# A change to a kernel

A Trainium2 kernel in raw Bass. Each change is traced through the code before it is run; then its result is given, and at the end why.

## The inputs

From the reference program:

~~~python
D_MODEL = 1024
BATCH = 1
SEQ = 512
DEPTH = 1
CHUNK = 64
POOL_WINDOWS = (2, 4, 8, 16)
POOL_GROUPS = len(POOL_WINDOWS)
D_POOL = D_MODEL // 2
POOL_GC = D_POOL // POOL_GROUPS
RWKV_HEAD = 64
D_RWKV = D_MODEL
RWKV_HEADS = D_RWKV // RWKV_HEAD
D_DECAY_LORA = 64
D_AAA_LORA = 64
D_GATE_LORA = 160
D_FF = 4 * D_MODEL
N_BRANCH = 2
D_SHIFTED = 3 * D_RWKV + D_DECAY_LORA + D_AAA_LORA + D_GATE_LORA
D_IN = D_POOL + D_SHIFTED + N_BRANCH * D_MODEL
SHIFT_SPLITS = (D_RWKV, 2 * D_RWKV, 3 * D_RWKV, 3 * D_RWKV + D_DECAY_LORA,
                3 * D_RWKV + D_DECAY_LORA + D_AAA_LORA)
ALPHA = (2 * DEPTH) ** 0.25
BETA = (8 * DEPTH) ** -0.25
LN_EPS = 1e-5
GN_EPS = 64e-5
kernel_name = "hybrid_pool_rwkv7_adaln_deepnorm"
_drawn_inputs = setup_inputs
def setup_inputs(seed: int = 0) -> dict:
    key = jax.random.key(seed)
    ks = jax.random.split(key, 28)
    L = DEPTH
    def nrm(k, shape, scale):
        return jax.random.normal(k, shape, jnp.float32) * scale
    return {
        "x": nrm(ks[0], (BATCH, SEQ, D_MODEL), 1.0),
        "c": nrm(ks[1], (BATCH, D_MODEL), 1.0),
        "w_ada": nrm(ks[2], (L, D_MODEL, 6 * D_MODEL), 0.5 * D_MODEL ** -0.5),
        "b_ada": nrm(ks[3], (L, 6 * D_MODEL), 0.02),
        "w_in": nrm(ks[4], (L, D_MODEL, D_IN), D_MODEL ** -0.5),
        "mu_shift": jax.random.uniform(ks[5], (L, D_SHIFTED), jnp.float32),
        "pool_mix": nrm(ks[6], (L, POOL_GROUPS, POOL_GC, POOL_GC), POOL_GC ** -0.5),
        "pool_scale": 1.0 + nrm(ks[7], (L, D_POOL), 0.1),
        "w_pool_up": nrm(ks[8], (L, D_POOL, D_MODEL), D_POOL ** -0.5),
        "w0": jax.random.uniform(ks[9], (L, D_RWKV), jnp.float32, -4.0, 1.0),
        "w_decay_up": nrm(ks[10], (L, D_DECAY_LORA, D_RWKV), 0.5 * D_DECAY_LORA ** -0.5),
        "a0": nrm(ks[11], (L, D_RWKV), 0.5),
        "w_aaa_up": nrm(ks[12], (L, D_AAA_LORA, D_RWKV), 0.5 * D_AAA_LORA ** -0.5),
        "w_gate_up": nrm(ks[13], (L, D_GATE_LORA, D_RWKV), D_GATE_LORA ** -0.5),
        "k_k": 0.85 + nrm(ks[14], (L, D_RWKV), 0.05),
        "k_a": 1.0 + nrm(ks[15], (L, D_RWKV), 0.05),
        "r_k": nrm(ks[16], (L, RWKV_HEADS, RWKV_HEAD), 0.1),
        "gn_g": 1.0 + nrm(ks[17], (L, D_RWKV), 0.05),
        "gn_b": nrm(ks[18], (L, D_RWKV), 0.02),
        "w_rwkv_up": nrm(ks[19], (L, D_RWKV, D_MODEL), D_RWKV ** -0.5),
        "w_out": nrm(ks[20], (L, D_MODEL, D_MODEL), BETA * D_MODEL ** -0.5),
        "ln1_g": 1.0 + nrm(ks[21], (L, D_MODEL), 0.05),
        "ln1_b": nrm(ks[22], (L, D_MODEL), 0.02),
        "w_ff1": nrm(ks[23], (L, D_MODEL, D_FF), D_MODEL ** -0.5),
        "w_ff2": nrm(ks[24], (L, D_FF, D_MODEL), BETA * D_FF ** -0.5),
        "ln2_g": 1.0 + nrm(ks[25], (L, D_MODEL), 0.05),
        "ln2_b": nrm(ks[26], (L, D_MODEL), 0.02),
    }
def setup_inputs(seed=0):
    import zlib
    import numpy as np
    out = dict(_drawn_inputs(seed))
    spreads = {}
    factors = {'w_decay_up': 5.059,
     'k_k': 8.0,
     'k_a': 5.424,
     'gn_g': 7.825,
     'gn_b': 28.394,
     'ln1_b': 2.713,
     'ln2_b': 2.806,
     'pool_scale': 3.348}
    for name, (base, spread) in spreads.items():
        noise = np.random.default_rng([zlib.crc32(name.encode()), seed]).standard_normal(out[name].shape)
        drawn = base * np.exp(spread * noise) if base else spread * noise
        out[name] = __import__('jax').numpy.asarray(drawn.astype(out[name].dtype))
    for name, factor in factors.items():
        out[name] = (out[name] * factor).astype(out[name].dtype)
    return out
~~~

## The kernel

This version passes the check below. Parts that the changes do not touch are left out, as marked.

~~~python
import itertools
from contextlib import ExitStack
import concourse.bass as bass
from concourse import mybir
P = 128
ALU = mybir.AluOpType
ACT = mybir.ActivationFunctionType
AX_X = mybir.AxisListType.X
F32 = mybir.dt.float32
F32R = mybir.dt.float32r
def build(nc, x, c, w_ada, b_ada, w_in, mu_shift, pool_mix, pool_scale, w_pool_up, w0, w_decay_up, a0,
          w_aaa_up, w_gate_up, k_k, k_a, r_k, gn_g, gn_b, w_rwkv_up, w_out, ln1_g, ln1_b, w_ff1, w_ff2,
          ln2_g, ln2_b, out):
    S, D = x.shape[1], x.shape[2]
    KT = D // P
# ... lines 16 to 36 left out
    with ctx:
# ... lines 38 to 43 left out
        def sem(name):
            if name not in sems:
                sems[name] = ctx.enter_context(nc.semaphore(name))
            return sems[name]
# ... lines 48 to 52 left out
        h2_hi, = same_place(("h2_hi", [P, KT, S], F32R))
        y = sb("y", [P, KT, S])
        RING = 2
        w_raw = [sb(f"w_raw{s}", [P, KT, P]) for s in range(RING)]
        w_hi = [sb(f"w_hi{s}", [P, KT, P], F32R) for s in range(RING)]
        w_lo = [sb(f"w_lo{s}", [P, KT, P], F32R) for s in range(RING)]
# ... lines 59 to 114 left out
        h2_lo, = same_place(("h2_lo", [P, KT, S], F32R))
# ... lines 116 to 129 left out
        a_hi, a_lo, a_sum = same_place(("a_hi", [P, 7, 2, S // 2], F32R), ("a_lo", [P, 7, 2, S // 2], F32R), ("a_sum", [P, 4, S // 2], F32))
# ... lines 131 to 133 left out
        b_low = [ctx.enter_context(nc.psum_tensor(f"bank{b}", [P, 512], F32)) for b in range(2)]
        pset = [ctx.enter_context(nc.psum_tensor(f"set{s}", [P, 2, 512], F32)) for s in range(3)]
        bank = [b_low[0][:, :], b_low[1][:, :]] + [pset[b // 2][:, b % 2, :] for b in range(6)]
# ... lines 137 to 203 left out
        def wait_made(eng, name, it):
            eng.wait_ge(sem("made"), made_at[name, it])
        def wait_kept(eng, name, it):
            if name in BY_ACT:
                eng.wait_ge(sem("act_kept"), len(BY_ACT) * it + BY_ACT.index(name) + 1)
            else:
                eng.wait_ge(sem("dve_kept"), len(BY_DVE) * it + BY_DVE.index(name) + 1)
        def wait_set_free(eng, name, it):
# ... lines 212 to 217 left out
            if prev == "O":
                eng.wait_ge(sem("o_taken"), of)
            elif prev == "yT":
                eng.wait_ge(sem("y_turned"), 2 * of)
            elif prev == "gate":
                eng.wait_ge(sem("y_ready"), of)
            elif prev == "bonus":
                eng.wait_ge(sem("bonus_taken"), of + 1)
            elif prev == "mod":
                eng.wait_ge(sem("mod2"), of)
            elif prev[:4] == "lora":
                eng.wait_ge(sem("lora_taken"), 2 * (2 * (of + 1) + int(prev[4]) + 1))
            elif prev[:4] == "norm":
                eng.wait_ge(sem("norm_taken"), 2 * (of + 1) + int(prev[4]) + 1)
            elif prev[:3] == "inv":
                eng.wait_ge(sem("inverse_taken"), 2 * (of + 1) + int(prev[3]) + 1)
            else:
                wait_kept(eng, prev, of)
                if prev[:2] == "BR":
                    wait_kept(eng, "LT" + prev[2], of)
                if prev in ("A2T", "A4T", "K"):
                    wait_kept(eng, {"A2T": "A2I", "A4T": "A4I", "K": "KI"}[prev], of)
# ... lines 240 to 264 left out
        FORMS = ("B11", "B21", "T2", "T1", "T3", "B22", "T4")
        NFORM = len(FORMS)
# ... lines 267 to 273 left out
        K_FF = len(srcs)
        DFF = w_ff1.shape[2]
        NU = DFF // (4 * P)
        PER = 4 + NFORM
        K_FORM = K_FF + 4
        srcs += [w_cols(w_ff1, m * P) for m in range(4)] + [None] * NFORM
        SLOT = (2, 0, 1, 3, 2, 0, 1, 3, 2, 0, 1)
# ... lines 281 to 300 left out
        before, seen = [], {}
# ... lines 302 to 312 left out
        ADA_USED = (4, 8, 10, 11, 13, 14, 16, 26)
        def ada_tile(kt):
            return flat_blocks(c1) if kt in (2, 4, 6) else y[:, KT - 2:KT, :].rearrange("p g t -> p (g t)")
        ADA_COUNT = (1, 2, 1, 3, 2, 4, 3, 5)
        def ada_before(kt):
            return (0, 1, 1, 2, 3, 4, 5, 6)[kt]
# ... lines 319 to 346 left out
        for g, at in enumerate(((2, 3), (4, 5, 7), (8, 9, 10, 11), (12, 13, 14, 15, 16))):
            for step, s in enumerate(at):
# ... lines 349 to 357 left out
        def raw_part(k):
            return cut_to(k, w_raw[raw_of[k]])
        def part_of(k, buf):
            return cut_to(k, buf[slot_of(k)])
        def two_by(tile):
            return tile[:, :, :].rearrange("p k n -> p (k n)").rearrange("p (i f) -> p i f", i=2)
        def load_chunk(sp, k):
            if raw_before[k] is not None:
                sp.wait_ge(sem("lo_ready"), raw_before[k] + 1)
            if raw_of[k] == 7:
                sp.wait_ge(sem("w_used"), K_PU[KT - 1] + 1)
            sp.dma_start(raw_part(k), srcs[k]).then_inc(sem(f"w_in{raw_of[k]}"), 16)
        LAST_FORM = dict(B11="T2", B12="T3", B21="T4", B22="B22")
        def load_out(sp, o):
            z, at = o // 4, o % 4
            if o >= 3:
                sp.wait_ge(sem("lo_ready"), K_OUT + o - 3 + 1)
            src = w_out[0, 2 * P * at:2 * P * (at + 1), z * S:(z + 1) * S].rearrange("(i p) f -> p i f", p=P)
            sp.dma_start(two_by(w_raw[3 + o % 3]), src).then_inc(sem(f"w_in{3 + o % 3}"), 16)
        def load_quarter(sp, u, name):
            raw, i, z = QUARTERS[name]
            if u:
                wait_low(sp, 4 + FORMS.index(LAST_FORM[name]), u - 1)
                if name == "B11":
                    sp.wait_ge(sem("summed_late"), u)
            elif name == "B22":
                sp.wait_ge(sem("w_used"), K_PU[KT - 1] + 1)
            else:
                sp.wait_ge(sem("lo_ready"), K_OUT + {"B11": 6, "B12": 7, "B21": 5}[name] + 1)
            src = w_ff2[0, (4 * u + 2 * i) * P:(4 * u + 2 * i + 2) * P, z * S:(z + 1) * S].rearrange("(i p) f -> p i f", p=P)
            sp.dma_start(two_by(w_raw[raw]), src).then_inc(sem(f"w_in{raw}"), 16)
        PRODUCTS = ((0, 4), (2, 0), (5, 4), (4, 6), (1, 4), (6, 6), (3, 4))
        OPENS = (True, True, False, True, False, False, False)
        FREED_BY = (6, None, 0, 5, 2, 3, 4)
        READ_INTO = ((0, 0), (0, 0), (0, 1), (2, 1), (2, 1), (0, 1), (2, 0))
# ... lines 393 to 398 stand in the diff
            for q in range(2):
                if n >= 1:
                    wait_made(sp, f"lora{q}", n - 2)
                cols = slice((2 * n + q) * P, (2 * n + q + 1) * P)
                sp.dma_start(lup[0:DW, q, 0, :], w_decay_up[0, :, cols]).then_inc(sem("lup_in"), 16)
                sp.dma_start(lup[DW:P, q, 0, :], w_aaa_up[0, :, cols]).then_inc(sem("lup_in"), 16)
        def gup_next(sp, n):
            if n >= 1:
                wait_made(sp, "gate", n)
            for q in range(2):
                cols = slice((2 * n + q) * P, (2 * n + q + 1) * P)
                sp.dma_start(lup[:, q, 1, :], w_gate_up[0, 0:P, cols]).then_inc(sem("gup_in"), 16)
                sp.dma_start(lup[DG1 * q:DG1 * (q + 1), q, 2, :], w_gate_up[0, P:DG, cols]).then_inc(sem("gup_in"), 16)
        LO_BY_DVE = (2, 3, 4, 5, 6)
        BACK = ((0, 0, 2), (0, 1, 0), (1, 1, 2), (1, 0, 6))
# ... lines 414 to 427 stand in the diff
                name = name or step
                seen[name] = seen.get(name, 0) + 1
                ins.then_inc(sem(name), 1)
                eng.wait_ge(sem(name), q * per[name] + (base[name] + seen[name]))
            return link
        def rounds_done(counts, per, rounds):
            for name, n in per.items():
                counts[name] = counts.get(name, 0) + n * rounds
        @block.sync
        def _(sp):
            for q in range(2 * KT):
                sec, kt = (1, 0)[q // KT], q % KT
                if q >= NADA:
                    sp.wait_ge(sem("ada_used"), q - NADA + 1)
                sp.dma_start(ada[q % NADA][:, :], w_ada[0, kt * P:(kt + 1) * P, sec * D:(sec + 1) * D]).then_inc(sem(f"ada_in{q % NADA}"), 16)
# ... lines 443 to 476 left out
            for m in (2, 0):
                load_chunk(sp, K_FF + m)
            load_out(sp, 6)
            load_chunk(sp, K_FF + 1)
            load_out(sp, 7)
            load_chunk(sp, K_FF + 3)
            load_quarter(sp, 0, "B22")
            sp.wait_ge(sem("pu_taken"), KT)
            for at, src in enumerate((ln2_g, ln2_b)):
# ... lines 486 to 499 left out
        def _(pool):
            counts = {}
            def link(ins, name=None):
                key = name or "pool_step"
                counts[key] = counts.get(key, 0) + 1
                ins.then_inc(sem(key), 1)
                pool.wait_ge(sem(key), counts[key])
# ... lines 507 to 543 left out
            def split_lo(k):
                pool.wait_ge(sem("hi_ready"), k + 1)
                link(pool.tensor_tensor(part_of(k, w_lo), raw_part(k), part_of(k, w_hi).bitcast(F32), ALU.subtract), "lo_ready")
            for k in range(5):
                split_lo(k)
            def over_tokens(dc):
                return dc[:, :, :, :].rearrange("p h g c -> p (h g c)").unsqueeze(2).to_broadcast([P, 16, C])
            def y_low(m):
                pool.wait_ge(sem("y_hi_ready"), m + 1)
                link(pool.tensor_tensor(y_lo[:, m, :], y[:, m, :], y_hi[:, m, :].bitcast(F32), ALU.subtract), "y_lo_ready")
            def slot(it, s):
# ... lines 555 to 571 left out
                if splitting(it, s) is not None:
                    split_lo(splitting(it, s))
# ... lines 574 to 576 left out
            for m in (PAIRS - 2, PAIRS - 1):
                y_low(m)
            for k in range(K_UP, K_FF + 2):
                split_lo(k)
            for half in range(2):
                for f in range(half, KT, half + 1):
                    pool.wait_ge(sem("h2_f32"), KT * half + f + 1)
# ... lines 584 to 602 stand in the diff
                    low_part(link, m, 1, units)
                last_sum(link, 1, units)
                for m in forms:
                    low_part(link, m, 1, units)
            per = {"lo_ready": 6, "summed_late": 1}
            with pool.Fori(0, NU - 2) as q:
                unit_lows(loop_link(pool, counts, q, per, "pool_step"), q, (7, 8, 9, 10))
# ... lines 610 to 616 left out
        def _(act):
            counts = {}
            def link(ins, name=None):
                key = name or "act_step"
                counts[key] = counts.get(key, 0) + 1
                ins.then_inc(sem(key), 1)
                act.wait_ge(sem(key), counts[key])
            def split_hi(k):
                if K_OUT <= k < K_FF:
                    act.wait_ge(sem("scaled"), k - K_OUT + 1)
# ... lines 627 to 633 stand in the diff
                        act.wait_ge(sem(f"w_in{QUARTERS[form][0]}"), 16 * (OUT_USES[QUARTERS[form][0]] + 1))
                else:
                    act.wait_ge(sem(f"w_in{raw_of[k]}"), 16 * uses[k])
                if before[k] is not None:
                    act.wait_ge(sem("w_used"), before[k] + 1)
                link(act.activation(part_of(k, w_hi), raw_part(k), ACT.Copy), "hi_ready")
                assert counts["hi_ready"] == k + 1
            def shift_first(k, dst, mucol, rows=P):
                act.wait_ge(sem("w_used"), k + 1)
# ... lines 643 to 657 left out
            for k in range(2):
                split_hi(k)
# ... lines 660 to 666 left out
            for k in (2, 3):
                split_hi(k)
            for k, (dst, mucol, rows) in enumerate(((xwa, 24, P), (xg0, 25, P), (xg1, 26, DG1))):
                if k == 2:
                    split_hi(4)
# ... lines 672 to 677 left out
            def keep(tile, name, it):
                wait_made(act, name, it)
                link(act.activation(by_half(tile), psum_flat(set_of(name)), ACT.Copy), "act_kept")
                assert counts["act_kept"] == len(BY_ACT) * it + BY_ACT.index(name) + 1
            def keep_pair(x, z, name, it):
                wait_made(act, name, it)
                link(act.activation(two_halves(x, z, int(name[2])), psum_pair(set_of(name)), ACT.Copy), "act_kept")
                assert counts["act_kept"] == len(BY_ACT) * it + BY_ACT.index(name) + 1
            def keep_first(tile, h, it):
# ... lines 687 to 689 left out
                assert counts["act_kept"] == len(BY_ACT) * it + BY_ACT.index(f"LT{h}") + 1
# ... lines 691 to 737 left out
            def gate_tanh(n, m):
                k = (K_GP, K_GR)[m][n]
                act.wait_ge(sem("w_used"), k + 1)
# ... lines 741 to 747 left out
            def load_ada(it, kt):
                tile = KT * it + kt
                if it or ada_before(kt):
                    act.wait_ge(sem("ada2_used"), KT * it + ada_before(kt))
                if kt == 2:
                    wait_made(act, "D1", it)
                act.dma_start(ada_tile(kt), w_ada[0, (tile % KT) * P:(tile % KT + 1) * P, (2 + it) * D:(3 + it) * D]).then_inc(sem(f"ada2_in{int(kt in (2, 4, 6))}"), 16)
            def slot(it, s):
# ... lines 756 to 768 left out
                elif k is not None and k < K_GATE:
                    g = k - NCHUNK
                    act.wait_ge(sem("w_used"), k + 1)
# ... lines 772 to 874 left out
            def high_raw(link, n):
                i = n % 2
                if n % 4 < 2:
                    link(act.activation(a_hi[:, 0, i, :], left[:, i, 0:S // 2], ACT.Copy), "a_hi")
                else:
                    link(act.activation(a_hi[:, 2:4, i, :], halves(right(n)), ACT.Copy), "a_hi")
            def high_sums(link, n, units=0):
                i = n % 2
                act.wait_ge(sem("a_summed"), units * 4 + (n + 1))
                if n % 4 < 2:
                    link(act.activation(a_hi[:, 1, i, :], a_sum[:, 0, :], ACT.Copy), "a_hi")
                else:
                    link(act.activation(a_hi[:, 4:7, i, :], a_sum[:, 1:4, :], ACT.Copy), "a_hi")
# ... lines 888 to 892 left out
            split_hi(K_UP)
# ... lines 894 to 897 left out
            split_hi(K_UP + 1)
            for g in range(2, GP):
                pool_scaled(g)
            split_hi(K_UP + 2)
            split_hi(K_RU[0] + 3)
            split_hi(K_PU[0] + 3)
            mixed_hi(0)
            for n in range(1, KT):
                if n + 3 < KT:
                    gate_tanh(n + 3, 0)
                    split_hi(K_GP[n + 3] + 3)
                    gate_tanh(n + 3, 1)
                    split_hi(K_GR[n + 3] + 3)
# ... lines 911 to 913 left out
                split_hi(K_RU[n] + 3)
# ... lines 915 to 918 left out
                split_hi(K_PU[n] + 3)
# ... lines 920 to 922 left out
            for o in range(3, NOUT):
                split_hi(K_OUT + o)
            for m in range(2):
                split_hi(K_FF + m)
# ... lines 927 to 933 left out
            def h2_high(half, f):
                act.wait_ge(sem("h2_f32"), KT * half + f + 1)
                link(act.activation(h2_hi[:, f, of_half(half)], h2_f32(half, f), ACT.Copy), "h2_hi")
            def residual(half, f):
                act.wait_ge(sem("h2_f32"), KT * half + f // 2 * 2 + 2)
                link(act.activation(res[:, f, of_half(half)], turned_x(half, f), ACT.Identity, scale=small[:, f:f + 1], bias=small[:, 8 + f:9 + f]),
                     "res_ready")
# ... lines 941 to 948 left out
            for f in range(1, 4):
                h2_high(0, f)
                residual(0, f - 1)
# ... lines 952 to 957 left out
            residual(0, 3)
            for f in range(KT):
                h2_high(1, f)
                if f % 2 == 1:
                    residual(0, 4 + f // 2)
                if f == 5:
                    split_hi(K_FF + 2)
            split_hi(K_FF + 3)
            def relu_of(link, m, q, base):
                act.wait_ge(sem("w_used"), q * PER + (base * PER + K_FF + m + 1))
                link(act.activation(f2[:, :], bank[m][:, :], ACT.Relu), "relu")
# ... lines 969 to 996 stand in the diff
            def split_again(link, m, q, base):
                if m < 4:
                    act.wait_ge(sem(f"w_in{CHUNK_RAW[m]}"), q * 16 + 16 * (uses[K_FF + m] + base))
                else:
                    form = FORMS[m - 4]
                    if form in SUMS:
                        act.wait_ge(sem("summed"), q * NSUM + (NSUM * base + SUMS.index(form) + 1))
                    elif form == "T4":
                        act.wait_ge(sem("summed_late"), q + (base + 1))
                    else:
                        act.wait_ge(sem(f"w_in{QUARTERS[form][0]}"), q * 16 + 16 * (OUT_USES[QUARTERS[form][0]] + 1 + base))
                act.wait_ge(sem("w_used"), q * PER + (base * PER + K_FF + BEFORE[m] + 1))
                raw = w_raw[CHUNK_RAW[m] if m < 4 else FORM_RAW[FORMS[m - 4]]]
                link(act.activation(w_hi[SLOT[m]][:, :, :], raw[:, :, :], ACT.Copy), "hi_ready")
            def unit(link, q):
                for m in range(4):
                    split_again(link, m, q, 1)
                for m in range(4):
                    if m == 1:
                        split_again(link, 4 + m, q, 1)
                    relu_of(link, m, q, 1)
                    high_raw(link, 4 + m)
                    high_sums(link, 4 + m, q)
                    if m != 1:
                        split_again(link, 4 + m, q, 1)
                for m in range(8, PER):
                    split_again(link, m, q, 1)
            per = {"hi_ready": PER, "relu": 4, "hidden_raw": 4, "a_hi": 8}
# ... lines 1025 to 1028 left out
            def out_tokens(at):
                half, z, first = BACK[at]
                act.wait_ge(sem("turned_back"), at + 1)
                for row in range(2):
                    link(act.activation(xt2[:, 2 * half + row, z * S:(z + 1) * S], bank[first + row], ACT.Copy), "out_tokens")
# ... lines 1034 to 1040 left out
        def _(dve):
            counts = {}
            def link(ins, name=None):
                key = name or "dve_step"
                counts[key] = counts.get(key, 0) + 1
                ins.then_inc(sem(key), 1)
                dve.wait_ge(sem(key), counts[key])
            dve.wait_ge(sem("c_turned"), 1)
            link(dve.tensor_copy(derived[:, CCOL:CCOL + KT], bank[0][:, 2 * P:2 * P + KT]), "c_cols")
# ... lines 1050 to 1052 left out
            def parameters():
                dve.wait_ge(sem("param_cols"), 1)
                turned = [bank[0][:, tab * P:(tab + 1) * P] for tab in range(2)]
# ... lines 1056 to 1063 left out
            for q in range(2 * KT):
                kt, half = q % KT, q // KT
# ... lines 1066 to 1068 left out
                if kt == 0:
                    link(dve.tensor_scalar(acc[:, half, :], ada[q % NADA][:, :], der(CS), None, ALU.mult), "ada_used")
                else:
                    link(dve.scalar_tensor_tensor(out=acc[:, half, :], in0=ada[q % NADA][:, :], scalar=der(CS + kt),
                                                  in1=acc[:, half, :], op0=ALU.mult, op1=ALU.add), "ada_used")
            dve.wait_ge(sem("mod_done"), 1)
            link(dve.scalar_tensor_tensor(out=mod[:, 8:16], in0=bank[1][:, 0:8], scalar=1.0, in1=params[:, 8:16], op0=ALU.add, op1=ALU.add),
                 "mod_ready")
            link(dve.tensor_tensor(mod[:, 0:8], bank[1][:, 8:16], params[:, 0:8], ALU.add), "mod_ready")
            link(dve.scalar_tensor_tensor(out=derived[:, NSH:NSH + 8], in0=bank[1][:, 8:16], scalar=-1.0, in1=params[:, 0:8], op0=ALU.mult,
                                          op1=ALU.subtract), "mod_ready")
# ... lines 1080 to 1185 left out
            def slot(it, s):
# ... lines 1187 to 1317 left out
                if work and s in ADA_USED:
                    kt = ADA_USED.index(s)
                    total = ada_sum(it)
                    dve.wait_ge(sem(f"ada2_in{int(kt in (2, 4, 6))}"), 16 * (ADA_COUNT[kt] + (3 if kt in (2, 4, 6) else 5) * it))
                    if kt == 0:
                        link(dve.tensor_scalar(total, ada_tile(kt), der(CS), None, ALU.mult), "ada2_used")
                    else:
                        link(dve.scalar_tensor_tensor(out=total, in0=ada_tile(kt), scalar=der(CS + kt), in1=total,
# ... lines 1326 to 1336 left out
            for g in range(GP):
                dve.wait_ge(sem("mp_hi_ready"), g + 1)
                link(dve.tensor_tensor(mp_lo[:, g, :], lnv[:, :], mp_hi[:, g, :].bitcast(F32), ALU.subtract), "mp_ready")
            def a_sums(link, n, part=None):
                i = n % 2
                x0, x1 = left[:, i, 0:S // 2], left[:, i, S // 2:S]
                if n % 4 < 2:
                    link(dve.tensor_tensor(a_sum[:, 0, :], x0, x1, ALU.subtract), "a_summed")
                    return
                if part != 1:
                    link(dve.tensor_tensor(a_sum[:, 1, :], x1, right(n)[:, S // 2:S], ALU.add))
                    link(dve.tensor_tensor(a_sum[:, 2, :], a_sum[:, 1, :], x0, ALU.subtract))
                if part != 0:
                    link(dve.tensor_tensor(a_sum[:, 3, :], right(n)[:, 0:S // 2], a_sum[:, 2, :], ALU.subtract), "a_summed")
            def low_raw(link, n, units=0):
                i = n % 2
                dve.wait_ge(sem("a_hi"), units * 8 + (2 * n + 1))
                if n % 4 < 2:
                    link(dve.tensor_tensor(a_lo[:, 0, i, :], left[:, i, 0:S // 2], a_hi[:, 0, i, :].bitcast(F32), ALU.subtract), "a_low")
                else:
                    link(dve.tensor_tensor(a_lo[:, 2:4, i, :], halves(right(n)), a_hi[:, 2:4, i, :].bitcast(F32), ALU.subtract), "a_low")
            def low_sums(link, n, units=0):
                i = n % 2
                dve.wait_ge(sem("a_hi"), units * 8 + (2 * n + 2))
                if n % 4 < 2:
                    link(dve.tensor_tensor(a_lo[:, 1, i, :], a_sum[:, 0, :], a_hi[:, 1, i, :].bitcast(F32), ALU.subtract), "a_low")
                else:
                    link(dve.tensor_tensor(a_lo[:, 4:7, i, :], a_sum[:, 1:4, :], a_hi[:, 4:7, i, :].bitcast(F32), ALU.subtract), "a_low")
            def lows(link, n, units=0):
                a_sums(link, n)
                low_raw(link, n, units)
                low_sums(link, n, units)
            def last_lows(link, n, unit, units=0):
                a_sums(link, n, 0)
                low_raw(link, n, units)
                a_sums(link, n, 1)
                take(link, unit, 0, 0, units)
                low_sums(link, n, units)
                take(link, unit, 0, 1, units)
            def low_tile(link, m, unit, units=0):
                dve.wait_ge(sem("hi_ready"), units * PER + (K_FF + PER * unit + m + 1))
                raw, slot = w_raw[CHUNK_RAW[m] if m < 4 else FORM_RAW[FORMS[m - 4]]], SLOT[m]
                link(dve.tensor_tensor(w_lo[slot][:, :, :], raw[:, :, :], w_hi[slot][:, :, :].bitcast(F32), ALU.subtract), "lo_by_dve")
            def summed(link, name, unit, units=0):
                def made(form):
                    return w_raw[FORM_RAW[form]][:, :, :]
                b12 = w_raw[QUARTERS["B12"][0]][:, :, :]
                if name == "T1":
                    loaded("B11", unit, units)
                    loaded("B12", unit, units)
                    if unit:
                        wait_low(dve, 4 + FORMS.index("T1"), unit - 1, units)
                    link(dve.tensor_tensor(made("T1"), b12, made("B11"), ALU.subtract), "summed")
                elif name == "T3":
                    loaded("B22", unit, units)
                    link(dve.tensor_tensor(made("T3"), made("B22"), b12, ALU.subtract), "summed")
                elif name == "T2":
                    link(dve.tensor_tensor(made("T2"), made("B22"), made("T1"), ALU.subtract), "summed")
# ... lines 1395 to 1402 left out
            def wait_half(unit, place, row, units=0):
                if row == 0:
                    dve.wait_ge(sem("half_made"), units * NFORM + (NFORM * unit + place + 1))
                else:
                    dve.wait_ge(sem("w_used"), units * PER + (K_FORM + unit * PER + place + 1))
            def take(link, unit, at, row, units=0, sequence=PLAIN):
                wait_half(unit, sequence.index(at), row, units)
                half, z = READ_INTO[at][0] // 2, READ_INTO[at][1]
                tokens = slice(half * S // 2, (half + 1) * S // 2)
                for b in range(2):
                    f = 4 * z + 2 * row + b
                    product = bank[PRODUCTS[at][1] + row][:, b * S // 2:(b + 1) * S // 2]
# ... lines 1415 to 1430 left out
            def take_out(j, z):
                if j < TB - 1:
                    dve.wait_ge(sem("out_made"), (TB - 1) * z + j + 1)
                else:
                    dve.wait_ge(sem("w_used"), K_OUT + 4 * z + 4)
                link(dve.tensor_tensor(part(j, z), bank[OUT_BANKS[z][j]], part(j, z), ALU.add), "out_taken")
                statistics(j, z)
            for n in range(KT):
                gate = G[:, 2 * (n % 4):2 * (n % 4) + 2, :]
                dve.wait_ge(sem("gated"), 2 * n + 2)
                dve.wait_ge(sem("w_used"), K_RU[n] + 1)
                link(dve.scalar_tensor_tensor(out=f2[:, :], in0=gate[:, 1, :], scalar=1.0, in1=bank[2 + n % 2], op0=ALU.add, op1=ALU.mult), "ru_taken")
                dve.wait_ge(sem("w_used"), K_PU[n] + 1)
                link(dve.scalar_tensor_tensor(out=f1[:, :], in0=gate[:, 0, :], scalar=1.0, in1=bank[6 + n % 2], op0=ALU.add, op1=ALU.mult), "pu_taken")
                link(dve.tensor_tensor(f1[:, :], f1[:, :], f2[:, :], ALU.add), "mix_sum")
                dve.wait_ge(sem("mixed_hi"), n + 1)
                link(dve.tensor_tensor(mix_lo[:, n, :], f1[:, :], mix_hi[:, n, :].bitcast(F32), ALU.subtract), "mixed")
# ... lines 1448 to 1456 left out
            def normalise(j):
                link(dve.tensor_scalar(xrows[:, j, :], xrows[:, j, :], small[:, 20 + 2 * j:21 + 2 * j], small[:, 36 + j:37 + j],
                                       ALU.subtract, ALU.mult), "x_hat_by_dve")
# ... lines 1460 to 1486 left out
            columns(1, 0)
            normalise(3)
            modulated(0, 6)
            modulated(0, 7)
            for f in range(KT):
                modulated(1, f)
                if f % 2 == 1:
# ... lines 1494 to 1519 stand in the diff
                low_tile(link, 2, 1, units)
                low_tile(link, 3, 1, units)
                summed(link, "T1", 1, units)
                summed(link, "T3", 1, units)
                for m in range(4):
                    if m == 1:
                        low_tile(link, 5, 1, units)
                    dve.wait_ge(sem("hidden_raw"), units * 4 + (4 + m + 1))
                    if m < 3:
                        lows(link, 4 + m, units)
                    else:
                        last_lows(link, 4 + m, 1, units)
                    if m == 0:
                        low_tile(link, 4, 1, units)
                        summed(link, "T2", 1, units)
                    if m == 2:
                        low_tile(link, 6, 1, units)
            per = {"summed": NSUM, "a_summed": 4, "a_low": 8, "lo_by_dve": 5, "taken": 2 * NFORM, "dve_step": 4 + 2 * NFORM}
# ... lines 1538 to 1543 left out
            def turned_statistics(at):
                half, z, first = BACK[at]
                for row in range(2):
# ... lines 1547 to 1551 left out
                    link(dve.bn_stats(stat[:, 2 * j + z, :], bank[first + row] if half else xt2[:, j, z * S:(z + 1) * S]))
            def gain(j):
                mean = small[:, 20 + 2 * j:21 + 2 * j]
                if j < 2:
                    link(dve.scalar_tensor_tensor(out=xt2[:, j, :], in0=xt2[:, j, :], scalar=mean, in1=ln_rows[:, 0, :],
                                                  op0=ALU.subtract, op1=ALU.mult))
                    return
                for half, z, first in BACK[2:]:
                    columns_of = slice(z * S, (z + 1) * S)
                    link(dve.scalar_tensor_tensor(out=xt2[:, j, columns_of], in0=bank[first + j % 2], scalar=mean, in1=ln_rows[:, 0, columns_of],
                                                  op0=ALU.subtract, op1=ALU.mult))
# ... lines 1563 to 1591 left out
        def _(pe):
            pe.wait_ge(sem("ident_ready"), 1)
            pe.wait_ge(sem("c_in"), 16)
            pe.transpose(bank[0][:, 2 * P:2 * P + KT], crow[:, :], ident[0:KT, 0:KT]).then_inc(sem("c_turned"), 1)
            pe.wait_ge(sem("params_in"), 16 * 15)
            pe.wait_ge(sem("c_cols"), 1)
            for tab in range(2):
                mm = pe.transpose(bank[0][:, tab * P:(tab + 1) * P], ptab[:, tab, :], ident[:, :])
            mm.then_inc(sem("param_cols"), 1)
            pe.wait_ge(sem("ones_ready"), 1)
            for half in range(2):
                pe.wait_ge(sem("ada_used"), KT * (half + 1))
                for f in range(KT):
                    mm = pe.matmul(bank[1][:, 8 * half + f:8 * half + f + 1], acc[:, half, f * P:(f + 1) * P],
# ... lines 1606 to 1619 left out
            def terms_of(k, m):
                kt, term = m // 3, m % 3
                w, hx = ((w_hi, h_hi), (w_hi, h_lo), (w_lo, h_hi))[term]
                width = srcs[k].shape[2]
                return in_bank(k)[0:width, :], w[slot_of(k)][:, kt, 0:width], hx[:, kt, :]
            def first_chunk_part(k, f, term):
                o, w, hx = terms_of(k, 3 * f + term)
                mm = pe.matmul(o, w, hx, start=(f, term) == (0, 0), stop=(f, term) == (KT - 1, 1))
                if (f, term) == (KT - 1, 1):
                    mm.then_inc(sem("w_used"), 1)
            LAG = 2
            for f in range(KT + LAG):
                if f < KT:
                    pe.wait_ge(sem("h_hi_ready"), f + 1)
                    pe.wait_ge(sem("lo_ready"), 1)
                    first_chunk_part(0, f, 0)
                    first_chunk_part(0, f, 2)
                if f >= LAG:
                    pe.wait_ge(sem("lo_ready"), 2)
# ... lines 1639 to 1646 left out
            for k in range(2, 5):
                pe.wait_ge(sem("hi_ready"), k + 1)
# ... lines 1649 to 1651 left out
                for at, m in enumerate(by_term):
                    if at == 2 * KT:
                        pe.wait_ge(sem("lo_ready"), k + 1)
                    o, w, hx = terms_of(k, m)
                    mm = pe.matmul(o, w, hx, start=(at == 0), stop=(at == 3 * KT - 1))
                mm.then_inc(sem("w_used"), 1)
            pieces_done = [0]
            def gemm_piece():
                k, part = 5 + pieces_done[0] // 6, pieces_done[0] % 6
                pieces_done[0] += 1
                if part == 0:
                    pe.wait_ge(sem("lo_ready"), k + 1)
# ... lines 1664 to 1669 left out
                for m in range(4 * part, 4 * part + 4):
                    o, w, hx = terms_of(k, m)
                    mm = pe.matmul(o, w, hx, start=(m == 0), stop=(m == 3 * KT - 1))
                if part == 5:
                    mm.then_inc(sem("w_used"), 1)
# ... lines 1675 to 1934 left out
            def product(k, o, hi, lo, free, ready=None, more=0):
                kts = srcs[k].shape[1]
                pe.wait_ge(sem("lo_ready"), more + (k + 1))
# ... lines 1938 to 1944 left out
                mm.then_inc(sem("w_used"), 1)
# ... lines 1946 to 1950 left out
            def rwkv_up(n):
                product(K_RU[n], bank[2 + n % 2], y_hi, y_lo, taken("ru_taken", n - 1),
                        (lambda kt: pe.wait_ge(sem("y_lo_ready"), kt + 1)) if n == 0 else None)
            def pool_up(n):
                product(K_PU[n], bank[6 + n % 2], mp_hi, mp_lo, taken("pu_taken", n - 1),
                        (lambda kt: pe.wait_ge(sem("mp_ready"), kt + 1)) if n == 0 else None)
            def mix_pool(g):
# ... lines 1958 to 1960 left out
                pe.matmul(bank[4 + g % 2], wmix[:, g, :], UP[g][:, :], start=True, stop=True).then_inc(sem("pool_mixed"), 1)
# ... lines 1962 to 1975 left out
            def quarters(unit, free, units=0, last=False):
                sequence = LAST if last else PLAIN
                for place, at in enumerate(sequence):
                    form, first = PRODUCTS[at]
                    wait_low(pe, 4 + (LOWS_LAST if last else PLAIN)[at], unit, units)
                    w = [two_by(half[SLOT[4 + at]]) for half in (w_hi, w_lo)]
                    for row in range(2):
# ... lines 1983 to 1986 left out
                        for b in range(2):
                            to = bank[first + row][:, b * S // 2:(b + 1) * S // 2]
                            columns = slice((2 * row + b) * P, (2 * row + b + 1) * P)
                            for i in range(2):
                                if row == 0 and b == 0:
                                    pe.wait_ge(sem("a_low"), units * 8 + (8 * unit + A_READY[form][i]))
# ... lines 1993 to 2004 left out
                    mm.then_inc(sem("w_used"), 1)
# ... lines 2006 to 2017 left out
            for o in range(NOUT - 2):
# ... lines 2019 to 2023 left out
                pe.wait_ge(sem("lo_ready"), k + 1)
                if z == 0:
                    pe.wait_ge(sem("mixed"), 2 * at + 2)
                wh, wl = two_by(w_hi[slot_of(k)]), two_by(w_lo[slot_of(k)])
                for j in range(TB):
                    for i in range(2):
                        for m, (a, w) in enumerate(((mix_hi, wh), (mix_lo, wh), (mix_hi, wl))):
                            mm = pe.matmul(bank[OUT_BANKS[z][j]], a[:, 2 * at + i, j * P:(j + 1) * P], w[:, i, :],
# ... lines 2032 to 2034 left out
                mm.then_inc(sem("w_used"), 1)
# ... lines 2036 to 2044 left out
            for o in (NOUT - 2, NOUT - 1):
                pe.wait_ge(sem("lo_ready"), K_OUT + o + 1)
            for j in range(TB):
                for o in (NOUT - 2, NOUT - 1):
                    k, at = K_OUT + o, o % 4
                    wh, wl = two_by(w_hi[slot_of(k)]), two_by(w_lo[slot_of(k)])
                    for i in range(2):
# ... lines 2052 to 2054 left out
                        for m, (a, w) in enumerate(((mix_hi, wh), (mix_lo, wh), (mix_hi, wl))):
                            mm = pe.matmul(bank[OUT_BANKS[1][j]], a[:, 2 * at + i, j * P:(j + 1) * P], w[:, i, :],
                                           start=False, stop=o == NOUT - 1 and i == 1 and m == 2)
                    if j == TB - 1:
                        mm.then_inc(sem("w_used"), 1)
# ... lines 2060 to 2063 left out
            def first_two(half, f):
# ... lines 2065 to 2067 left out
                elif f % 2 == 0:
# ... lines 2069 to 2071 left out
                for n in range(2):
                    k = K_FF + n
                    if (half, f) == (0, 0):
                        pe.wait_ge(sem("lo_ready"), k + 1)
                    for m, (w, hx) in enumerate(((w_hi, h2_hi), (w_hi, h2_lo), (w_lo, h2_hi))):
                        mm = pe.matmul(bank[n][:, columns], w[slot_of(k)][:, f, :], hx[:, f, columns], start=(half, f, m) == (0, 0, 0),
                                       stop=(f == KT - 1 and m == 2), skip_group_check=True)
                    if (half, f) == (1, KT - 1):
                        mm.then_inc(sem("w_used"), 1)
# ... lines 2081 to 2088 left out
            pe.wait_ge(sem("res_ready"), 4)
            turn_x_hat(1, 4)
            for f in range(KT):
                first_two(1, f)
            def hidden_chunk(m, units, base):
                slot = SLOT[m]
                wait_low(pe, m, base, units)
                for kt in range(KT):
                    for at, (w, hx) in enumerate(((w_hi, h2_hi), (w_hi, h2_lo), (w_lo, h2_hi))):
                        mm = pe.matmul(bank[m][:, :], w[slot][:, kt, :], hx[:, kt, :], start=(kt == 0 and at == 0),
                                       stop=(kt == KT - 1 and at == 2))
# ... lines 2100 to 2114 stand in the diff
                        pe.wait_ge(sem("res_ready"), KT + 2 + 2 * row)
                    elif unit == 0 and at == 3:
                        pe.wait_ge(sem("res_ready"), 2 * KT)
                    elif unit and at in (0, 3):
                        pe.wait_ge(sem("taken"), units * (2 * NFORM) + (2 * NFORM * (unit - 1) + 2 * (6, 0, 0, 5)[at] + row + 1))
                    elif at == 1:
                        pe.wait_ge(sem("relu"), units * 4 + (4 * base + row + 1))
# ... lines 2122 to 2124 left out
            def next_unit(q, last=False):
                for m in range(4):
# ... lines 2127 to 2130 left out
                    hidden_chunk(m, q, 1)
# ... lines 2132 to 2139 left out
def kernel(**inputs):
# ... lines 2141 to 2150 left out
    for i, (shape, dtype) in enumerate(_OUTS):
# ... lines 2152 to 2157 left out
~~~

## The check

Each version is built for the chip and then run in the instruction-level simulator with its race detector on. The run must end, and the outputs must be finite and agree with the reference within bounds. A version can fail by a data race, a semaphore race, a deadlock, NaN or inf, wrong values, a read of memory that it has not written, or a refusal by the build. The simulator fills memory that was never written with NaN and refuses most reads of bytes that still belong to an earlier tile.

## Change 1, to the kernel above

~~~diff
--- before.py
+++ after.py
@@ -393,6 +393,7 @@
         FIRST_READ = (0, 2, 3, 6)
         OUT_BANKS = ((4, 5, 0, 1), (2, 3, 6, 7))
         SUMS = ("T1", "T3", "T2")
+        FIRST_SUMS = ("T1", "T2", "T3")
         NSUM = len(SUMS)
         A_READY = ((1, 3), (2, 4), (5, 7), (5, 7), (6, 8), (6, 8), (6, 8))
         def lup_next(sp, n):
@@ -414,14 +415,16 @@
         PLAIN, LAST = (0, 1, 2, 3, 4, 5, 6), (0, 1, 2, 3, 5, 4, 6)
         LOWS_LAST = LAST
         def wait_low(eng, m, unit, units=0):
-            if m in LO_BY_DVE and (unit or m > 3):
+            if (m, unit) == (3, 0):
+                eng.wait_ge(sem("chunk_3_lo"), 1)
+            elif m in LO_BY_DVE and (unit or m > 3):
                 eng.wait_ge(sem("lo_by_dve"), units * 5 + (5 * unit + m - 3))
             elif unit == 0 and m < 4:
                 eng.wait_ge(sem("lo_ready"), K_FF + m + 1)
             elif m < 4:
-                eng.wait_ge(sem("lo_ready"), units * 6 + (K_FF + 4 + 6 * (unit - 1) + 4 + m + 1))
+                eng.wait_ge(sem("lo_ready"), units * 6 + (K_FF + 3 + 6 * (unit - 1) + 4 + m + 1))
             else:
-                eng.wait_ge(sem("lo_ready"), units * 6 + (K_FF + 4 + 6 * unit + m - 7 + 1))
+                eng.wait_ge(sem("lo_ready"), units * 6 + (K_FF + 3 + 6 * unit + m - 7 + 1))
         def loop_link(eng, counts, q, per, step):
             base, seen = {name: counts.get(name, 0) for name in per}, {}
             def link(ins, name=None):
@@ -584,19 +587,19 @@
                     pool.wait_ge(sem("h2_hi"), KT * half + f + 1)
                     link(pool.tensor_tensor(h2_lo[:, f, of_half(half)], h2_f32(half, f), h2_hi[:, f, of_half(half)].bitcast(F32), ALU.subtract),
                          "h2_lo_by_pool")
-            for k in (K_FF + 2, K_FF + 3):
-                split_lo(k)
+            split_lo(K_FF + 2)
             def low_part(link, m, unit, units=0):
                 pool.wait_ge(sem("hi_ready"), units * PER + (K_FF + PER * unit + m + 1))
                 raw = w_raw[CHUNK_RAW[m] if m < 4 else FORM_RAW[FORMS[m - 4]]]
                 link(pool.tensor_tensor(w_lo[SLOT[m]][:, :, :], raw[:, :, :], w_hi[SLOT[m]][:, :, :].bitcast(F32), ALU.subtract), "lo_ready")
             def last_sum(link, unit, units=0):
-                pool.wait_ge(sem("summed"), units * NSUM + (NSUM * unit + SUMS.index("T2") + 1))
+                pool.wait_ge(sem("summed"), units * NSUM + (NSUM * unit + (SUMS if unit else FIRST_SUMS).index("T2") + 1))
                 wait_low(pool, 4 + FORMS.index("B21"), unit, units)
                 t4 = w_raw[FORM_RAW["T4"]][:, :, :]
                 link(pool.tensor_tensor(t4, t4, w_raw[FORM_RAW["T2"]][:, :, :], ALU.subtract), "summed_late")
+            low_part(link, 7, 0)
             last_sum(link, 0)
-            for m in range(7, PER):
+            for m in range(8, PER):
                 low_part(link, m, 0)
             def unit_lows(link, units, forms):
                 for m in (0, 1):
@@ -627,7 +630,7 @@
                 elif srcs[k] is None:
                     form = FORMS[k - K_FORM]
                     if form in SUMS:
-                        act.wait_ge(sem("summed"), SUMS.index(form) + 1)
+                        act.wait_ge(sem("summed"), FIRST_SUMS.index(form) + 1)
                     elif form == "T4":
                         act.wait_ge(sem("summed_late"), 1)
                     else:
@@ -969,28 +972,26 @@
                 if base:
                     act.wait_ge(sem("a_low"), q * 8 + 8 * base)
                 link(act.activation(left[:, m, :] if m < 2 else right(m), f2[:, :], ACT.Square), "hidden_raw")
-            relu_of(link, 0, 0, 0)
-            high_raw(link, 0)
+            split_hi(K_FORM)
+            for m in range(2):
+                relu_of(link, m, 0, 0)
+                high_raw(link, m)
+            high_sums(link, 0)
             residual(1, 4)
-            high_sums(link, 0)
-            split_hi(K_FORM)
-            split_hi(K_FORM + 1)
-            relu_of(link, 1, 0, 0)
-            high_raw(link, 1)
             residual(1, 5)
             high_sums(link, 1)
+            split_hi(K_FORM + 1)
             relu_of(link, 2, 0, 0)
             high_raw(link, 2)
+            split_hi(K_FORM + 2)
+            high_sums(link, 2)
             residual(1, 6)
             residual(1, 7)
-            high_sums(link, 2)
-            split_hi(K_FORM + 2)
             relu_of(link, 3, 0, 0)
             high_raw(link, 3)
-            residual(1, 0)
             high_sums(link, 3)
             split_hi(K_FORM + 3)
-            for f in range(1, 4):
+            for f in range(4):
                 residual(1, f)
             for m in range(8, PER):
                 split_hi(K_FF + m)
@@ -1494,26 +1495,26 @@
                     dve.wait_ge(sem("h2_hi"), KT + f)
                     link(dve.tensor_tensor(h2_lo[:, f - 1, of_half(1)], h2_f32(1, f - 1), h2_hi[:, f - 1, of_half(1)].bitcast(F32),
                                            ALU.subtract), "h2_lo_by_dve")
-            for name in ("T1", "T3"):
-                summed(link, name, 0)
+            summed(link, "T1", 0)
+            dve.wait_ge(sem("hi_ready"), K_FF + 3 + 1)
+            link(dve.tensor_tensor(part_of(K_FF + 3, w_lo), raw_part(K_FF + 3), part_of(K_FF + 3, w_hi).bitcast(F32), ALU.subtract), "chunk_3_lo")
+            low_tile(link, 4, 0)
             def takes(link, unit, units=0):
                 for at in range(1, NFORM):
                     for row in range(2):
                         take(link, unit, at, row, units)
-            for m in range(4):
-                if m == 1:
-                    low_tile(link, 5, 0)
+            for m in range(2):
                 dve.wait_ge(sem("hidden_raw"), m + 1)
-                if m < 3:
-                    lows(link, m)
-                else:
-                    dve.wait_ge(sem("res_ready"), KT)
-                    last_lows(link, m, 0)
-                if m == 0:
-                    low_tile(link, 4, 0)
-                    summed(link, "T2", 0)
-                if m == 2:
-                    low_tile(link, 6, 0)
+                lows(link, m)
+            summed(link, "T2", 0)
+            low_tile(link, 5, 0)
+            dve.wait_ge(sem("hidden_raw"), 3)
+            lows(link, 2)
+            low_tile(link, 6, 0)
+            dve.wait_ge(sem("hidden_raw"), 4)
+            dve.wait_ge(sem("res_ready"), KT)
+            last_lows(link, 3, 0)
+            summed(link, "T3", 0)
             dve.wait_ge(sem("res_ready"), 2 * KT)
             takes(link, 0)
             def unit_sums(link, units):
@@ -2100,15 +2101,15 @@
                 mm.then_inc(sem("w_used"), 1)
             pe.wait_ge(sem("h2_f32"), KT)
             pe.wait_ge(sem("res_ready"), KT)
-            pe.wait_ge(sem("hi_ready"), K_FF + 3)
-            terms = [(w_hi, h2_hi), (w_hi, h2_lo), (w_lo, h2_hi)]
-            for at, (w, hx) in enumerate(terms):
-                if at == 2:
-                    wait_low(pe, 2, 0)
-                for kt in range(KT):
-                    mm = pe.matmul(bank[2][:, :], w[SLOT[2]][:, kt, :], hx[:, kt, :], start=(at == 0 and kt == 0), stop=(at == 2 and kt == KT - 1))
-            mm.then_inc(sem("w_used"), 1)
-            hidden_chunk(3, 0, 0)
+            for m in (2, 3):
+                pe.wait_ge(sem("hi_ready"), K_FF + m + 1)
+                for at, (w, hx) in enumerate(((w_hi, h2_hi), (w_hi, h2_lo), (w_lo, h2_hi))):
+                    if at == 2:
+                        wait_low(pe, m, 0)
+                    for kt in range(KT):
+                        mm = pe.matmul(bank[m][:, :], w[SLOT[m]][:, kt, :], hx[:, kt, :], start=(at == 0 and kt == 0),
+                                       stop=(at == 2 and kt == KT - 1))
+                mm.then_inc(sem("w_used"), 1)
             def ff_free(unit, units, base):
                 def free(at, row):
                     if unit == 0 and at == 0:
~~~

### Trace

1. The hunks, in order.
- Hunk 1: adds `FIRST_SUMS = ("T1", "T2", "T3")`, the unit-0 order of `summed`.
- Hunk 2: `wait_low` sends chunk 3 of unit 0 to the new semaphore `chunk_3_lo`; `lo_ready` offsets drop from `K_FF + 4` to `K_FF + 3`.
- Hunk 3 (Pool): `split_lo(K_FF + 3)` is removed; `low_part(7, 0)` moves ahead of `last_sum`, and the `summed` index is changed.
- Hunk 4 (ACT): the unit-0 form waits use `FIRST_SUMS`.
- Hunk 5 (ACT): unit 0 is reordered. `split_hi(K_FORM)` goes first, then both `relu_of`/`high_raw` for m = 0, 1, then `high_sums(0)`. Semaphores `relu`, `hidden_raw`, `a_hi`, `hi_ready`, `res_ready`.
- Hunk 6 (DVE): w_lo of chunk 3 is made here; T1, T2, T3 and the `low_tile` calls are reordered around `lows`.
- Hunk 7 (PE): chunks 2 and 3 go term by term into banks 2 and 3.

2. Do the `lo_ready` counts still match? Pool ends the chunks at `split_lo(K_FF + 2)`, count K_FF+3. `low_part(link, 7, 0)` makes K_FF+4. `wait_low` for m=7, unit 0 asks K_FF+3+0+7-7+1 = K_FF+4. For m=10 it asks K_FF+7, and Pool has made 7, 8, 9, 10, giving K_FF+7. For unit 1, m=0 it asks K_FF+3+4+0+1 = K_FF+8, the next one. The counts agree.

3. Is w_lo slot 3 safe with DVE as its writer? Chunk 3 has `SLOT[3]` = 3, and so has form m=7. DVE waits `hi_ready` K_FF+4, and ACT's split for chunk 3 waits the `w_used` of the slot's previous user. Pool's m=7 write waits `hi_ready` K_FF+8. The ACT split behind that needs chunk 3's `w_used` (the `before` table is left out; `BEFORE` serves the same purpose later). PE counts that `w_used` only after `wait_low(pe, 3, 0)`, which is `chunk_3_lo` ≥ 1. The two new inputs are read as fp32 in SBUF, like those Pool had, and the output is the same `w_lo`.

4. The sums. `summed` now counts T1=1, T2=2, T3=3. ACT asks `FIRST_SUMS.index(form) + 1`, which gives the same numbers, and Pool asks 2 for T2. In unit 1 Pool asks 3·1+2+1 = 6, which with `SUMS` is T2 again. T2 reads T1 and B22. `LAST_FORM` pairs B11 with T2, suggesting T2 lands in B11's raw buffer, though `FORM_RAW` is left out. `low_tile(link, 4, 0)` precedes T2 on DVE, and its `hi_ready` wait covers ACT's read of B11. Whether DVE has seen B22 loaded before T2, now that T3 and its `loaded("B22", ...)` come later, matters. T2's branch shows no `loaded` call. Previously `summed("T3")` waited for B22 before T2; now T1 calls only `loaded("B11")` and `loaded("B12")`. Nothing printed on DVE before T2 waits for the B22 DMA. That is a second suspicion, taken up in step 8.

5. Does the ACT order still match the counts on `a_hi`? The waits were not altered: `low_raw` asks `a_hi` ≥ 2n+1 and `low_sums` asks ≥ 2n+2, which encode raw0, sums0, raw1, sums1. The new ACT code increments:
- `high_raw(0)`: a_hi = 1, writes `a_hi[:, 0, 0, :]`
- `high_raw(1)`: a_hi = 2, writes `a_hi[:, 0, 1, :]`
- `high_sums(0)`: a_hi = 3, writes `a_hi[:, 1, 0, :]`
- `high_sums(1)`: a_hi = 4
- raw2 5, sums2 6, raw3 7, sums3 8

For n = 0, `low_sums` waits for 2, which now means raw1, and it reads `a_hi[:, 1, 0, :]`, whose writer is increment 3.

6. Does another wait order that pair? `high_sums(0)` waits `a_summed` ≥ 1, which DVE gives at `a_sums(0)`, before `low_raw(0)` and `low_sums(0)`. So ACT's write and DVE's read both follow `a_summed` = 1, with nothing between them. DVE's `link` waits cover only its own increments. The write/read pair on `a_hi[:, 1, 0, :]` is therefore unordered.

7. The reuse of `a_sum[:, 0, :]` is hit as well. `high_sums(0)` reads it on ACT. DVE's `lows(1)` begins with `a_sums(1)`, which rewrites it after only `hidden_raw` ≥ 2. Formerly `low_sums(0)`'s wait for 2 proved that ACT had read it. Now `hidden_raw` = 2 and `a_hi` = 2 both precede `high_sums(0)`, so this write against that read is also unordered. n = 1 asks 3 and 4: raw1 and sums1 are covered. n = 2 asks 5, 6 and n = 3 asks 7, 8: both match. Only the first pair is out of step. Unit 1 keeps the order raw, sums.

8. B22 before T2. The DMA goes out on SP after `load_chunk(K_FF + 3)`, whose completion DVE learns through `hi_ready` K_FF+4. B22 goes out later, so that does not prove B22 landed. ACT's own B22 wait comes with form 9, after T2. On the printed lines this is another possible race; the body of `loaded` and lines 1395 to 1402 are left out.

9. Deadlock? ACT does `split_hi(K_FORM)` before anything that needs DVE's `low_tile(4)`, and it needs only chunk 0's `w_used`. `high_sums(1)` gets `a_summed` = 2 from `a_sums(1)`, then `split_hi(K_FORM + 1)` feeds `low_tile(5)`. `split_hi(K_FORM + 2)` feeds `low_tile(6)` after `lows(2)`; `lows(2)` itself needs `high_sums(2)`, which follows that split, and the split needs only T2 and chunk 2's `w_used`. `last_lows(3)` gives `a_summed` = 4 before its first `take`. `low_part(7)` waits for ACT's `split_hi(K_FORM + 3)`, reached after `high_sums(3)`. No cycle appears.

10. Residuals keep the order 4, 5, 6, 7, 0..3, so PE's `KT + 2 + 2 * row` (10, 12) and `2 * KT` still mean the same banks. Chunks 2 and 3 on PE each open with `start` at the first product and wait `hi_ready` first. Both come after `res_ready` ≥ KT.

11. Weighing. The surest fault is in unit 0: `a_hi` ≥ 2 is met by `high_raw(1)`, leaving DVE's `low_sums(0)` unordered with ACT's `high_sums(0)`, and `a_sums(1)` unordered with the same instruction's read. The increments of `a_hi` all come from one engine in order, so the semaphore itself is sound; the memory is not. The B22 load adds a possible race. Wrong values could follow, but a race detector should meet the overlap first. The forecast is a data race.

Verdict before the run: it fails with a data race (chance of passing: 3 in 100).

### Result

The version read memory that it had not written, or went out of bounds.

~~~text
RuntimeError: Attempt to read data for sbuf tensor a_hi (id: 97) accessed memory that's potentially conflicting with
  - mix_hi (line 39, 
~~~

## Trying a fix

Step 5 found it: `a_hi` count 2 now belongs to `high_raw(1)`, so `low_sums(0)` reads bytes still `mix_hi`'s (line 39; message cut). Count 3 also cures step 7, keeping ACT's new order. Steps 4 and 8: T2 needs its own `loaded("B22", ...)` wait.

~~~diff
--- before.py
+++ after.py
@@ -1359,5 +1359,5 @@
             def low_sums(link, n, units=0):
                 i = n % 2
-                dve.wait_ge(sem("a_hi"), units * 8 + (2 * n + 2))
+                dve.wait_ge(sem("a_hi"), units * 8 + (2 * n + 2 + (n == 0)))
                 if n % 4 < 2:
                     link(dve.tensor_tensor(a_lo[:, 1, i, :], a_sum[:, 0, :], a_hi[:, 1, i, :].bitcast(F32), ALU.subtract), "a_low")
@@ -1393,4 +1393,5 @@
                     link(dve.tensor_tensor(made("T3"), made("B22"), b12, ALU.subtract), "summed")
                 elif name == "T2":
+                    loaded("B22", unit, units)
                     link(dve.tensor_tensor(made("T2"), made("B22"), made("T1"), ALU.subtract), "summed")
             def loaded(quarter, unit, units=0):
~~~

Count 3 is `high_sums(0)`, which needs only `a_summed` 1, so no cycle arises, and `a_sums(1)` follows ACT's read. Later counts stay. The repeated B22 wait adds no increment and was already met before T2 in the old order. The remaining risk is in left-out aliases: `left[:, 1]` is now written before ACT waits for `a_summed` 1, and `loaded` is not printed. A pass is likely. Chance of passing: 83 in 100.

The patched version passed the check.

The run confirms the raised `a_hi` wait, which cures the fault and keeps ACT's new order whole; the patched version was not run on a chip. It does not show that T2 "needs its own `loaded("B22", ...)` wait": no run tested that hunk alone, and `loaded` and lines 1395 to 1402 are left out, so it is a guess. In unit 1 the wait repeats the one before T3.

## Why change 1 failed

The deciding rule comes from `wait_ge` and the kernel's numbering: a wait for a count proves only the increments up to it, so a wait that alone guards a write must ask for at least that write's number. Before the change ACT issued raw 0, sums 0, raw 1, sums 1, which made `2 * n + 2` right for n = 0. A chip would be exposed too: the engines synchronize only through semaphores, per the Trainium skill's architecture page, so DVE could compute `a_lo` from stale bytes.

The trace in hindsight. Steps 5 and 6 reached the real cause; step 11 chose the wrong class. It said "a race detector should meet the overlap first" without asking whose bytes `a_hi[:, 1, 0, :]` holds before increment 3. The printed line `a_hi, a_lo, a_sum = same_place(...)` and the check's text, which refuses a read of bytes still belonging to an earlier tile, pointed to a refused read.

The suspicion of steps 4 and 8 is not part of the message. Both hunks went into one run, so the pass does not tell whether B22 was already ordered before T2 by a left-out line. Step 7's overwrite of `a_sum` was real by the code, and the same raised wait closes it. Step 9 is wrong that `split_hi(K_FORM)` "needs only chunk 0's `w_used`": by the printed branch for forms it also waits for the load of B11, which adds no cycle.

To carry over. When one engine's increments of a shared semaphore are reordered, recheck every wait that encodes the old order, and raise each one that no longer reaches the write or read it guards, unless another wait orders that pair. A wait that now asks for more than it needs, as `low_raw(1)` does with 3, is still safe if it closes no cycle. If the buffer overlays an older tile and this is its first use, expect an early read to be refused as another tile's data before it is called a race.
